# A change to a kernel

A Trainium2 kernel in raw Bass. Each change is traced through the code before it is run; then its result is given, and at the end why.

## The inputs

From the reference program:

~~~python
D_MODEL = 1024
BATCH = 1
SEQ = 512
DEPTH = 1
CHUNK = 64
QBLK = 128
A_QBLK = CHUNK
HEAD_DIM = 64
A_HEADS = 8
A_DIM = A_HEADS * HEAD_DIM
IDX_HEADS = 8
IDX_DIM = 64
TOPK_MAX = 256
B_HEADS = 8
B_DIM = B_HEADS * HEAD_DIM
C_HEADS = 4
C_HEAD_DIM = 128
C_DIM = C_HEADS * C_HEAD_DIM
N_MEM = 256
N_BRANCH = 3
D_FF = ((8 * D_MODEL // 3 + 255) // 256) * 256
REL_BUCKETS = 32
REL_MAX_DIST = 128
EPS = 1e-6
SPLIT_SIZES = (A_DIM, A_DIM, A_DIM, IDX_HEADS * IDX_DIM, IDX_DIM, IDX_HEADS,
               B_DIM, B_DIM, B_DIM, C_DIM, N_BRANCH * D_MODEL)
N_IN = sum(SPLIT_SIZES)
DEPTH_2 = 2
N_A = DEPTH_2 // 2
N_B = DEPTH_2 - N_A
PLE_DIM = 256
ROPE_THETA = 10000.0
A_HEADS_2 = 4
A_DQK = 128
A_DV = 256
A_QK = A_HEADS_2 * A_DQK
A_VW = A_HEADS_2 * A_DV
A_CONV = 4
A_CHUNK = 64
A_COLS = 2 * A_QK + 3 * A_VW + 2 * A_HEADS_2
B_KV_HEADS = 4
B_HD = 128
DILATED_GROUPS = ((128, 1), (512, 4), (2048, 16))
B_GROUPS = len(DILATED_GROUPS)
B_QW = B_GROUPS * B_KV_HEADS * B_HD
def setup_inputs(seed=0):
    out = dict(first_inputs(seed))
    for name, value in second_inputs(seed + 1).items():
        if name != "x":
            out[name + "_2"] = value
    return out
def setup_inputs(seed=0):
    import zlib
    import numpy as np
    out = dict(_drawn_inputs(seed))
    spreads = {}
    factors = {'b_gate': 8.0,
     'g_mem': 8.0,
     'g_mix_post': 3.319,
     'g_ffn_pre': 3.147,
     'g_ffn_post': 4.719,
     'hnorm_a_2': 3.598,
     'norm_kv_2': 8.0,
     'knorm_2': 8.0,
     'norm_b_2': 8.0,
     'qnorm_b_2': 8.0,
     'ple_norm_2': 7.307}
    for name, (base, spread) in spreads.items():
        noise = np.random.default_rng([zlib.crc32(name.encode()), seed]).standard_normal(out[name].shape)
        drawn = base * np.exp(spread * noise) if base else spread * noise
        out[name] = __import__('jax').numpy.asarray(drawn.astype(out[name].dtype))
    for name, factor in factors.items():
        out[name] = (out[name] * factor).astype(out[name].dtype)
    return out
~~~

## The kernel

This version passes the check below. Parts that the changes do not touch are left out, as marked.

~~~python
from contextlib import ExitStack
import math
import numpy as np
import concourse.bass as bass
from concourse import mybir
F32 = mybir.dt.float32
F32R = mybir.dt.float32r
ALU = mybir.AluOpType
ACT = mybir.ActivationFunctionType
AX_X = mybir.AxisListType.X
ds = bass.ds
P = 128
S = 512
# ... lines 14 to 16 left out
SLAB = 2048
# ... lines 18 to 30 left out
STAGES = [("mk", 2), ("mv", 2), ("cq", 2), ("ik", 1), ("iq", 2), ("aqk", 4), ("av", 2), ("bqk", 4),
# ... lines 32 to 37 left out
BASE, EV_A, EV_V, COUNT = {}, {}, {}, dict(STAGES)
def _number_stages():
    g = a = v = 0
    for name, n in STAGES:
        BASE[name], EV_A[name], EV_V[name] = g, a, v
# ... lines 43 to 59 left out
DILATED_ORDER = (1, 2, 0)
# ... lines 61 to 107 left out
def head_and_tile(n):
    return 2 * (n // 8) + n % 2, n % 8 // 2
N_VEC = 12
LAG_T, LAG_OUT = 3, 4
BESIDE_C = [("iq", 0, 0, 5), ("iq", 1, 5, 8), ("aqk", 0, 13, 7)]
BESIDE_A = [("bqk", s, 8 * s, 8) for s in range(4)]
SCORE_STEPS = [6, 7, 8, 9, 10, 11, 14, 15, 16, 17, 18, 19]
IK_W = 72
# ... lines 116 to 124 left out
def score_bank(j):
    return 2 if j < 6 else 0
# ... lines 127 to 143 left out
def _program(nc, A, ctx):
    SB0 = 16512
    ARENA = 115
    def place(name, kib, words, dtype=F32, parts=P):
        return nc.alloc_sbuf_tensor_at(name, [parts, words], dtype, offset=SB0 + int(kib * 1024))
    def arena(name, kib, words, dtype=F32, parts=P):
        return place(name, ARENA + kib, words, dtype, parts)
    def sem(name):
        return ctx.enter_context(nc.semaphore(name))
    resid = place("resid", 0, NT * D)
    R3 = resid[:].rearrange("p (t d) -> p t d", t=NT)
    raw = place("raw", 16, 2 * SLAB)
    w_hi = place("w_hi", 32, 2 * SLAB, F32R)
    w_lo = place("w_lo", 48, 2 * SLAB, F32R)
    h_hi = place("h_hi", 64, KD * S, F32R)
    h_lo = place("h_lo", 80, KD * S, F32R)
    sq = place("sq", 96, len(SQ) * P)
    dil = place("dil", 99.5, 4 * P)
    rope = place("rope", 104.5, NT * 128)
    gain_row = place("gain_row", 108.5, D)
    col = place("col", 112.5, V_ROWS)
    SMALL = [113.0]
    def small(name, words):
        t = place(name, SMALL[0], words)
# ... lines 168 to 201 left out
    iq_stack, ik_hi, ik_low = place("iq_stack", 0, 8 * S, F32R), arena("ik_hi", 24, S, F32R), arena("ik_low", 16, S, F32R)
    relu = arena("relu", 74, 4 * S)
    iw_row = arena("iw_row", 26, S, parts=8)
    masks, work = arena("masks", 48, PACK), arena("work", 53, PACK)
    bqk_hi, bqk_lo = arena("bqk_hi", 16, 8 * S, F32R), place("bqk_lo", 0, 8 * S, F32R)
    yb_hi, yb_lo = arena("yb_hi", 16, 4 * S, F32R), arena("yb_lo", 24, 4 * S, F32R)
    bv = arena("bv", 63, NT * HALF)
    stick_a = [arena(f"stick_a{n}", k, PACK) for n, k in enumerate((71, 82, 48, 53))]
    sp_hi, sp_lo = arena("sp_hi", 87, PACK, F32R), arena("sp_lo", 58, PACK, F32R)
    stacked = [place("stacked0", 104.5, 3 * S, F32R), arena("stacked1", 76, 3 * S, F32R)]
    sums_r = place("sums_r", 103.5, 2 * P, F32R)
    aqkT = arena("aqkT", 32, 8 * S)
    ya_hi, ya_lo = arena("ya_hi", 32, 4 * S, F32R), arena("ya_lo", 40, 4 * S, F32R)
    av = arena("av", 58, NT * HALF)
    onehot = arena("onehot", 54, SPAN, parts=BUCKETS)
    rel_sb = arena("rel_sb", 57, 8, parts=BUCKETS)
    bias_row = arena("bias_row", 60, SPAN, parts=8)
# ... lines 219 to 225 stand in the diff
    term, summed = arena("term", 84, S), arena("summed", 86, S)
    rows_out = arena("rows_out", 0, ROW)
    f_hi, f_lo = arena("f_hi", 0, NF * S, F32R), arena("f_lo", 44, NF * S, F32R)
    ff_sig, ff_prod = arena("ff_sig", 88, S), arena("ff_prod", 90, S)
    y_hi, y_lo = [ya_hi, yb_hi, yc_hi], [ya_lo, yb_lo, yc_lo]
    qk2T = arena("qk2T", 0, KD * S)
    V1W = 257
    v1 = arena("v1", 16, NT * 4 * V1W)
    o2, z2 = arena("o2", 33, ROW), arena("z2", 49, ROW)
    conv = [arena(f"conv{a}", 65 + 2 * a, S) for a in range(2)]
    convsig = [arena(f"convsig{a}", 69 + 2 * a, S) for a in range(2)]
    decay = [arena("decay0", 65, PACK), place("decay1", 99.5, PACK)]
    wts = [arena("wts0", 70, PACK), place("wts1", 85, PACK)]
    rows4 = [arena(n, 75 + 2 * i, S, parts=4) for i, n in enumerate(["i_row", "f_row", "nf_row", "a_row", "m_row", "em_row"])]
    i_row, f_row, nf_row, a_row, m_row, em_row = rows4
    m_all = [arena(f"m_all{h}", 75 + 2 * h, S) for h in range(3)] + [place("m_all3", 106.5, S)]
    y2_hi, y2_lo = arena("y2_hi", 0, KD * S, F32R), arena("y2_lo", 65, KD * S, F32R)
    ple_proj, ple_gate = arena("ple_proj", 33, ROW), arena("ple_gate", 49, ROW)
    p_rows = place("p_rows", 64, NT * 256)
    pT_hi, pT_lo = place("pT_hi", 68, 2 * S, F32R), place("pT_lo", 72, 2 * S, F32R)
# ... lines 246 to 257 left out
    k3R = place("k3_residues", 101.5, 4 * S)
# ... lines 259 to 264 left out
    prob3T = [place(f"prob3T{a}", k, S) for a, k in enumerate((80, 82, 86))]
    prob_y = place("prob_y", 84, S)
    y3_hi, y3_lo = place("y3_hi", 64, 4 * S, F32R), place("y3_lo", 72, 4 * S, F32R)
    banks = ctx.enter_context(nc.psum_tensor("banks", [P, 8, 512], F32))
# ... lines 269 to 283 left out
    ev_a, ev_v = sem("emptied_by_scalar"), sem("emptied_by_vector")
# ... lines 285 to 291 left out
    x_mm, x_relu, x_acc = sem("index_mm"), sem("index_relu"), sem("index_acc")
    at_log, at_neg, at_exp, at_norm = sem("logits"), sem("logits_negated"), sem("exponents"), sem("probs")
    at_tr, at_trc, at_out, at_hi, at_lo = (sem(n) for n in ("probs_T", "probs_T_copied", "attn_out", "attn_hi", "attn_lo"))
# ... lines 295 to 300 left out
    st_z, st_ln, st_sp, st_r, st_a, st_am, st_pv, st_hi, st_lo = (sem(n) for n in (
        "stick_z", "stick_ln", "stick_sp", "stick_r", "stick_a", "stick_masked", "stick_pv", "stick_hi", "stick_lo"))
    cv, cv_sig = sem("conv_done"), sem("conv_sig")
    merge_step, ffn_step = sem("merge_step"), sem("ffn_step")
    lo_merged, lo_ffn, cv_mul = sem("merged_lo_made"), sem("ffn_lo_made"), sem("conv_first_silu")
    iw_T, iw_made = sem("index_weights_T"), sem("index_weights")
    m_abs, m_rows, m_colT, m_cols = (sem(n) for n in ("gate_rows_ln", "gate_rows", "gate_cols_T", "gate_cols"))
    m_s, m_e, m_em, m_w, m_out, m_h, m_ss, m_ms, m_rs, m_y = (sem(n) for n in (
        "mlstm_s", "mlstm_decay", "mlstm_masked", "mlstm_w", "mlstm_out", "mlstm_h", "mlstm_ss", "mlstm_ms", "mlstm_rs", "mlstm_y"))
    v1_ones = sem("v1_ones")
    rp_pow = sem("rope_k_pow")
    rp_sq, rp_ms, rp_rs, rp_done, rp_T, rp_Tc = (sem(n) for n in (
        "rope_squares", "rope_ms", "rope_rs", "rope_done", "rope_T", "rope_T_copied"))
    v_out, v_in = sem("values_out"), sem("values_by_residue_in")
    k_turned = sem("keys_by_residue")
    dl_log, dl_min, dl_exp, dl_sum = (sem(n) for n in ("dilated_logits", "dilated_minima", "dilated_exps", "dilated_far_sums"))
    sx_out, sx_in = sem("statistics_out"), sem("statistics_in")
# ... lines 318 to 324 stand in the diff
    def slot_of(tensor, slot, words=SLAB):
        return tensor[:, slot * SLAB:slot * SLAB + words]
    def wait_tile(eng, stage, t, c=0):
        if t < NT - 1:
            eng.wait_ge(tile_done, (NT - 1) * (GROUP_NO[stage] + c) + t + 1)
        else:
            eng.wait_ge(slab_used, BASE[stage] + COUNT[stage] // GROUPS[stage] * (c + 1))
    def stick_at(h):
        return 1024 + 1536 * (h % 2)
    LATER, FIRST = slice(512, PACK), slice(0, 512)
    def diagonals(buf):
        return [buf[:, 0:1024].rearrange("p (t c) -> p t c", t=2)[:, :, 0:P],
                buf[:, TILE_AT[3]:TILE_AT[3] + 2 * P].rearrange("p (t c) -> p t c", t=2)]
    def squares_no(norm, t, pre):
        return SQUARES[norm] + ((3, 4, 7, 8) if pre else (1, 2, 5, 6))[t]
    def near_at(h, t):
        return near[h][:, (2 * t - 1) * P if t else 0:(2 * t + 1) * P]
    def unit_of(u):
        x, far_unit, n = u // 16, 1 - u % 16 // 8, u % 8
        return x, far_unit, 2 * x + n // 4, n % 4
    def stat_at(buf, u, s):
        x, far_unit, h, i = unit_of(u)
        at_ = 4 * (4 * far_unit + i) + 2 * s + h % 2
        return buf[x][:, at_:at_ + 1]
    def share_at(h, far_unit, i):
        at_ = 2 * (4 * far_unit + i) + h % 2
        return w_share[h // 2][:, at_:at_ + 1]
    def logit_bank(pair):
        return 6 + pair % 2 if pair < 4 else pair % 4
    def far_unit_no(u):
# ... lines 355 to 359 left out
    def _(sp):
# ... lines 361 to 369 left out
        def load(stage, pieces, first=0, count=None, unroll=2):
            def body(i, s, j):
# ... lines 372 to 374 left out
                for dst, src in pieces(slot, s, j):
                    sp.dma_start(dst, src).then_inc(slab_in[slot], 16)
            over_slabs(sp, stage, body, first, count, unroll)
        def columns(w, c0, rows=D, width=256):
            kt = rows // P
            def pieces(slot, s, j):
                dst = slot_of(raw, slot, kt * width).rearrange("p (k c) -> p k c", k=kt)
                src = w[:, ds(c0 + width * j, width)].rearrange("(k p) c -> p k c", p=P)
                return [(dst[:, q:q + kt // 2], src[:, q:q + kt // 2]) for q in (0, kt // 2)]
            return pieces
        def load_wide(stage, w, order=(0, 1, 2)):
            per = COUNT[stage] // WIDE[stage]
            for s in range(COUNT[stage]):
                g = BASE[stage] + s
                c, row = order[s // per], s % per * HALF
                dst = slot_of(raw, g % 2).rearrange("p (k c) -> p k c", k=4)
                sp.wait_ge(lo_made, g - 1)
                for q in (0, 2):
                    sp.dma_start(dst[:, q:q + 2], w[row + q * P:row + (q + 2) * P, HALF * c:HALF * (c + 1)].rearrange("(k p) c -> p k c", p=P)
# ... lines 394 to 398 left out
        def index_pieces(slot, s, j):
            dst = slot_of(raw, slot, KD * IK_W).rearrange("p (k c) -> p k c", k=KD)
            src = w_in[:, C_IK:C_IK + IK_W].rearrange("(k p) c -> p k c", p=P)
            return [(dst[:, q:q + 4], src[:, q:q + 4]) for q in (0, 4)]
# ... lines 403 to 413 left out
        load("iq", columns(w_in, C_IQ))
# ... lines 415 to 418 left out
        def stack(h):
            pair, rows, at_ = h // 2, slice(64 * (h % 2), 64 * (h % 2) + 64), stacked[h % 2]
            if h == 0:
                sp.wait_ge(ev_a, EV_A["bqk"] + 3)
# ... lines 423 to 425 left out
            if h == 4:
                sp.wait_ge(ev_a, EV_A["bqk"] + 4)
# ... lines 428 to 430 left out
            blocks = at_[:].bitcast(F32).rearrange("p (b n) -> p b n", b=3)
            hi, lo = (x[rows, :].bitcast(F32).rearrange("p (b n) -> p b n", b=8) for x in (bqk_hi, bqk_lo))
            q, k = pair, 4 + pair
# ... lines 434 to 461 left out
        def ffn_pieces(slot, s, j):
            dst = slot_of(raw, slot).rearrange("p (b k c) -> p b k c", b=2, k=KD)
            return [(dst[:, b], A["w_ffn_in"][:, ds(b * D_FF + j * P, P)].rearrange("(k p) c -> p k c", p=P)) for b in range(2)]
        load("ffn_in", ffn_pieces)
        load("ffn_out", full_rows(A["w_ffn_out"]))
        def gate_pieces(slot, s, j):
            dst = slot_of(raw, slot, KD * P).rearrange("p (k c) -> p k c", k=KD)
            return [(dst[:, :, 32 * b:32 * b + 4], A["w_in_a_2"][:, 4096 + 4 * b:4100 + 4 * b].rearrange("(k p) c -> p k c", p=P))
# ... lines 470 to 480 left out
        sp.wait_ge(ev_a, EV_A["kv3"] + 2)
# ... lines 482 to 505 left out
    def _(pool):
# ... lines 507 to 578 left out
        for g in range(BASE["iq"], BASE["aqk"] + 2):
            for quarter in range(4):
                lo_quarter(g, quarter, iq_lo if g == BASE["iq"] else None)
# ... lines 582 to 584 left out
        for u in range(32):
            h, t = head_and_tile(u)
# ... lines 587 to 668 left out
    def _(pe):
        def mm(out, lhsT, rhs, start, stop, **kw):
            return pe.matmul(out, lhsT, rhs, start=start, stop=stop, **kw)
        def mm3(out, l_hi, l_lo, r_hi, r_lo, start, stop):
            mm(out, l_hi, r_hi, start, False)
            mm(out, l_hi, r_lo, False, False)
            return mm(out, l_lo, r_hi, False, stop)
# ... lines 676 to 697 left out
        def wait_slab(stage, i, s, j, unroll=2, whole=True):
            g, slot, _ = at(BASE[stage], i, s, unroll)
            for ev, table, share in ((ev_a, EV_A, 0), (ev_v, EV_V, 1)):
# ... lines 701 to 733 left out
        def gemm_T(stage, x_hi, x_lo, kt=KD, tok=S, first=0, count=None, after=None, whole=True):
# ... lines 735 to 746 left out
        def gemm_wide(stage, c, x_hi, x_lo, half, kt=KD, ready=None, bank_free=None, between=None, after_tile=None):
            per = kt // 4
            for s in range(per):
# ... lines 750 to 754 left out
                for t in range(NT):
                    if s == 0 and bank_free is not None:
                        bank_free(t)
                    for k in range(4 * s, 4 * s + 4):
                        if t == 0 and ready is not None:
                            ready(k)
                        at_ = slice(k * S + t * P, k * S + (t + 1) * P)
                        ins = mm3(banks[:, 4 * half + t, :], x_hi[:, at_], x_lo[:, at_], hi[:, k % 4, :], lo[:, k % 4, :], k == 0, k == kt - 1)
# ... lines 763 to 770 left out
        def gemm_rows(stage, x_hi, x_lo, kt=KD, tok=S, width=256, first=0, count=None, after=None, between=None, whole=True, begun=0):
            def body(i, s, j, ready=None):
# ... lines 773 to 777 left out
                for t, k in order[begun:]:
# ... lines 779 to 781 left out
                    at_ = slice(k * tok + t * P, k * tok + (t + 1) * P)
                    if t == 0 and ready is not None:
                        ready(k)
                    ins = mm3(banks[:, 2 * slot + b, c * width:(c + 1) * width], x_hi[:, at_], x_lo[:, at_],
# ... lines 786 to 789 left out
        mm(banks[0:8, 2, 0:512], rel_sb[:], onehot[:, 0:512], True, True)
        mm(banks[0:8, 3, 0:SPAN - 512], rel_sb[:], onehot[:, 512:SPAN], True, True).then_inc(bias_mm, 1)
# ... lines 792 to 809 left out
        mm(banks[:, 4, 0:N_MEM], const("nones"), root_diag[:], True, True).then_inc(root_row, 1)
# ... lines 811 to 830 left out
        def products_beside(beside, step):
            for stage, s, b, k in in_step(beside, step):
                slot = (BASE[stage] + s) % 2
                in_pieces = (stage, s) == ("iq", 0)
                if b == k == 0:
                    wait_slab(stage, 0, s, s, whole=not in_pieces)
                if in_pieces and b == 0 and k in (0, 2, 4):
                    pe.wait_ge(iq_lo, k // 2 + 1)
                if in_pieces and b == 0 and k == 6:
                    pe.wait_ge(lo_made, BASE["iq"] + 1)
# ... lines 841 to 852 left out
        pe.wait_ge(ev_a, EV_A["ik"])
        pe.wait_ge(ev_v, EV_V["ik"])
        U_C, U_A, U_D = 0, 16, 48
        for step in range(16 + LAG_OUT):
            if step < 16:
                h, t = divmod(step, 4)
                attn_logits(U_C + step, lambda u: mm(banks[:, 4 + u % 2, 0:N_MEM], cqT[:, h * S + t * P:h * S + (t + 1) * P],
                                                     mkT[:, h * N_MEM:(h + 1) * N_MEM], True, True))
            if 0 <= step - LAG_T < 16:
                u = step - LAG_T
                attn_transposes(U_C + u, prob[(U_C + u) % 4], 2)
            if step >= LAG_OUT:
                u = step - LAG_OUT
                h, t = divmod(u, 4)
                pe.wait_ge(at_trc, U_C + u + 1)
                if u == 0:
                    pe.wait_ge(iw_made, 1)
                if t == 0 and h >= 1:
                    pe.wait_ge(at_lo, h)
                for m in range(2):
                    ins = mm(banks[:, 7, t * P:(t + 1) * P], mv[:, m * HALF + h * P:m * HALF + (h + 1) * P],
                             probT[(U_C + u) % 2][:, m * P:(m + 1) * P], m == 0, m == 1)
                ins.then_inc(at_out, 1)
            if step == 1:
                pe.wait_ge(ev_v, EV_V["ik"] + 1)
                for t in range(NT):
# ... lines 879 to 886 stand in the diff
                    queries = iq_stack[:, (2 * pair + b) * S + t * P:(2 * pair + b) * S + (t + 1) * P]
                    mm(banks[:, score_bank(j) + b, 0:(t + 1) * P], queries, ik_low[:, 0:(t + 1) * P], True, False)
                    mm(banks[:, score_bank(j) + b, 0:(t + 1) * P], queries, ik_hi[:, 0:(t + 1) * P], False, True).then_inc(x_mm, 1)
            if step == 13:
                pe.wait_ge(x_relu, 12)
            products_beside(BESIDE_C, step)
        pe.wait_ge(x_relu, 24)
        gemm_T("aqk", h_hi, h_lo, first=1, count=3)
        gemm_rows("av", h_hi, h_lo)
        def pair_logits(n):
            pe.wait_ge(at_neg, U_A + n)
            for m in (n, n + 1):
                h, t = head_and_tile(m)
                rows = slice(64 * (m % 2), 64 * (m % 2) + 64)
                w = (t + 1) * P
                mm(banks[:, 4 + m % 2, 0:w], aqkT[rows, (h // 2) * S + t * P:(h // 2) * S + (t + 1) * P],
                   aqkT[rows, (4 + h // 2) * S:(4 + h // 2) * S + w], True, True).then_inc(at_log, 1)
        def pair_outputs(n):
            pe.wait_ge(at_trc, U_A + n + 2)
            if n == 0:
                pe.wait_ge(ev_a, EV_A["bqk"])
                pe.wait_ge(ev_v, EV_V["bqk"])
            pair, t = n // 8, n % 8 // 2
            if t == 0:
                pe.wait_ge(at_lo, 4 + pair)
            for kt in range(t + 1):
# ... lines 913 to 919 stand in the diff
            slot = wait_slab("bv", 0, 0, 0)
            hi, lo = (slot_of(w, slot).rearrange("p (k c) -> p k c", k=KD) for w in (w_hi, w_lo))
# ... lines 922 to 927 stand in the diff
                first_rows_of_bv(*((0, 3), (3, 6), (6, 8))[step - 33])
# ... lines 929 to 935 stand in the diff
            return (slot_of(w, slot, 12 * P).rearrange("p (k c) -> p k c", k=12) for w in (w_hi, w_lo))
        def gate_logits(slot, bank, first, stop):
            hi, lo = gate_weights(slot)
            for k in range(first, stop):
                ins = mm3(banks[:, bank, :], hi[:, k], lo[:, k], h_hi[:, k * S:(k + 1) * S], h_lo[:, k * S:(k + 1) * S], k == 0, k == KD - 1)
            return ins
        def gate_up(slot, bank, s, first, stop):
            hi, lo = gate_weights(slot)
            for k in range(first, stop):
                ins = mm3(banks[:, bank, :], hi[:, KD + k], lo[:, KD + k], y_hi[s % 3][:, k * S:(k + 1) * S],
                          y_lo[s % 3][:, k * S:(k + 1) * S], k == 0, k == 3)
            return ins
        def gate_slab(i, s):
            slot = wait_slab("gate", i, s, s + 6 * i, 6)
            gate_logits(slot, 2 * slot, 0, KD)
            gate_up(slot, 2 * slot + 1, s, 0, 4).then_inc(slab_used, 1)
# ... lines 952 to 969 left out
        def stick_z_mm(h, tiles):
            q_hi, q_lo, keys = (stacked[h % 2][:, n * S:(n + 1) * S] for n in range(3))
            pe.wait_ge(st_in[h % 2], 64 * (h // 2 + 1))
            for kt in tiles:
                mm(stick_tiles(h)[kt], keys[:, kt * P:(kt + 1) * P], q_hi[:, kt * P:], kt != 3, False, skip_group_check=True)
                ins = mm(stick_tiles(h)[kt], keys[:, kt * P:(kt + 1) * P], q_lo[:, kt * P:], False, False, skip_group_check=True)
            ins.then_inc(st_z, 1)
        def stick_sums(h, part, pairs):
            for jt, kt in pairs:
                off = (kt - jt) * P
                ins = mm(stick_tiles(h)[jt][:, off:], sums_r[:, 0:P] if jt == kt else sums_r[:, P:2 * P],
                         part[:, TILE_AT[kt]:TILE_AT[kt] + TILE_N[kt]], False, part is sp_lo and kt == NT - 1, skip_group_check=True)
            return ins
        def stick_pair(p):
# ... lines 984 to 986 left out
            for kt in range(NT):
                for b in range(2):
                    h = 2 * p + b
                    ins = mm(banks[64 * b:64 * b + 64, 0, kt * P:], bv[:, kt * HALF + h * 64:kt * HALF + (h + 1) * 64],
                             stick_a[h % 4][:, TILE_AT[kt]:TILE_AT[kt] + TILE_N[kt]], kt == 0, kt == NT - 1, skip_group_check=True)
            ins.then_inc(st_pv, 1)
        def first_stick_z():
            pe.wait_ge(at_lo, 8)
            pe.wait_ge(ev_a, EV_A["bv"] + 1)
# ... lines 996 to 1002 left out
        for step in range(1, 8 + 2):
# ... lines 1004 to 1009 left out
            if step == 3:
                pe.wait_ge(ev_a, EV_A["gate"])
# ... lines 1012 to 1048 left out
        def gemm_whole(stage, x_hi, x_lo, ready=None, ahead_of_last=None):
# ... lines 1050 to 1055 left out
            for s, products in turns:
# ... lines 1057 to 1059 left out
                for q, t in products:
# ... lines 1061 to 1067 left out
                    elif s == 0 and (q, t) == (0, 0):
                        wait_emptied(EV_A[stage], EV_V[stage])
                    at_ = slice(k * S + t * P, k * S + (t + 1) * P)
                    for half in range(2):
                        c = slice(half * 512, half * 512 + 512)
                        ins = mm3(banks[:, 2 * t + half, :], x_hi[:, at_], x_lo[:, at_], hi[:, q, c], lo[:, q, c],
# ... lines 1074 to 1087 left out
        def by_halves(name, slabs):
            for half, t0 in (("A", 0), ("B", 2)):
# ... lines 1090 to 1093 left out
                for n, (bank, blocks, weights_of, made) in enumerate(slabs):
                    for b, k in [(b, k) for k0 in (0, 4) for b in range(blocks) for k in range(k0, k0 + 4)]:
# ... lines 1096 to 1101 left out
                        at_ = slice(k * S + c.start, k * S + c.stop)
                        ins = mm3(banks[:, bank + b, c], weights_of(w_hi, b, k), weights_of(w_lo, b, k), h_hi[:, at_], h_lo[:, at_],
# ... lines 1104 to 1134 left out
        wait_emptied(EV_A["v2"], EV_V["v2"])
        gemm_wide("v2", 1, h_hi, h_lo, 0)
        for c in range(2):
            wait_emptied(EV_A["v2"] + 2 * (c + 1), EV_V["v2"] + 2 * (c + 1))
# ... lines 1139 to 1146 left out
        def head_logits(h):
            for kt in range(NT):
                ins = mm(flat[:, TILE_AT[kt]:TILE_AT[kt] + TILE_N[kt]], qk2T[:, (4 + h) * S + kt * P:(4 + h) * S + (kt + 1) * P],
                         qk2T[:, h * S + kt * P:(h + 1) * S], kt != 3, kt in (0, 2, 3), skip_group_check=True)
            ins.then_inc(m_s, 1)
        gemm_wide("z2", 0, h_hi, h_lo, 0, bank_free=lambda t: pe.wait_ge(ev_a, EV_A["o2"] + 4 + t + 1))
        gemm_wide("z2", 1, h_hi, h_lo, 1, after_tile={(0, 0): gate_columns, (1, 2): lambda: head_logits(0)})
        for step in range(1, 4 + 1):
# ... lines 1155 to 1157 left out
            if step >= 1:
                h = step - 1
                if step == 1:
                    pe.wait_ge(ev_a, EV_A["wout2"])
# ... lines 1162 to 1166 left out
                for t in range(NT):
                    if h:
                        pe.wait_ge(m_h, 4 * (h - 1) + t + 1)
                    for kt in range(t + 1):
                        off = TILE_AT[kt] + (t - kt) * P
                        ins = mm(banks[:, 4 + t, 0:V1W], wts[h % 2][:, off:off + P], v1[:, (4 * kt + h) * V1W:(4 * kt + h + 1) * V1W], kt == 0, kt == t)
# ... lines 1173 to 1182 left out
        def gated_addition(g_name, gate_stage, plain_stage, p_hi, p_lo, between=None):
            def rows_ahead(first, count):
                for k in range(first, first + count):
                    bank = transposed_bank(g_name, k)
                    emptied, table = (ev_v, EV_V) if bank % 2 else (ev_a, EV_A)
# ... lines 1188 to 1191 left out
            wait_emptied(EV_A[gate_stage], EV_V[gate_stage])
            gemm_wide(gate_stage, 0, h_hi, h_lo, 0, ready=transposed_ahead(g_name, rows_of(xs), begun=True))
            gemm_wide(gate_stage, 1, h_hi, h_lo, 1, between=between)
        def columns_0():
            pe.wait_ge(r_cols, 4)
            pe.wait_ge(ev_a, EV_A["pg0"] + 4)
            transposes("kv3", rows_of(resid), 4)
        def columns_1():
            pe.wait_ge(r_cols, 8)
            pe.wait_ge(ev_a, EV_A["kv3"])
# ... lines 1202 to 1228 left out
        wait_emptied(EV_A["q3"], EV_V["q3"])
# ... lines 1230 to 1247 left out
        def pair_of_logits(pair):
            bank = logit_bank(pair)
            for b in range(2):
                x, far_unit, h, i = unit_of(2 * pair + b)
                c0 = 256 * b
                if far_unit:
                    for w in (1, 2):
                        ins = mm(banks[:, bank, c0 + (w - 1) * P:c0 + w * P], q3T[:, (4 * w + h) * S + i * P:(4 * w + h) * S + (i + 1) * P],
                                 k3R[:, h * S + i * P:h * S + (i + 1) * P], True, True)
                else:
                    k0 = max(0, (i - 1) * P)
                    ins = mm(banks[:, bank, c0:c0 + (i + 1) * P - k0], q3T[:, h * S + i * P:h * S + (i + 1) * P],
# ... lines 1260 to 1271 left out
        for pair in (2, 3):
            pe.wait_ge(dl_min, 2 * (pair - 2) + 2)
            pair_of_logits(pair)
# ... lines 1275 to 1277 left out
        for pair in range(4, 16):
            if pair < 8:
                free(pair - 4)
            else:
                pe.wait_ge(dl_min, 2 * (pair - 4) + 2)
            pair_of_logits(pair)
            if pair == 5:
                pe.wait_ge(dl_min, 8)
            if pair % 2:
                n = pair // 2 - 2
# ... lines 1288 to 1301 left out
        def head_outputs(group):
# ... lines 1303 to 1305 left out
            if n < 2:
# ... lines 1307 to 1313 left out
                for t in (2 * n, 2 * n + 1):
                    for kt in range(max(0, t - 1), t + 1):
                        ins = mm(out[:, t * P:(t + 1) * P], v3[:, kt * HALF + h * P:kt * HALF + (h + 1) * P], probs[:, m * P:(m + 1) * P],
                                 t == 0, False, skip_group_check=True)
                        m += 1
            else:
# ... lines 1320 to 1322 left out
                for c in range(4):
                    ins = mm(rows[:, :, c], v3R[:, c * HALF + h * P:c * HALF + (h + 1) * P], probs[:, c * P:(c + 1) * P],
                             False, c == 3, skip_group_check=True)
# ... lines 1326 to 1328 left out
        def head_products(k, tiles):
            pe.wait_ge(lo_made, g + 1)
            pe.wait_ge(at_lo, 8 + k + 1)
            for t in tiles:
                at_ = slice(k * S + t * P, k * S + (t + 1) * P)
                ins = mm3(banks[:, t, :], y3_hi[:, at_], y3_lo[:, at_], out_hi[:, k, :], out_lo[:, k, :], k == 0, k == 3)
# ... lines 1335 to 1362 left out
    def _(act):
# ... lines 1364 to 1397 left out
        def to_T(dst, tok=S, scale=1.0, shift=0):
            def empty(i, s, j, slot):
                act.activation(dst[:, ds((2 * j + shift) * tok, tok)], banks[:, 2 * slot, 0:tok], ACT.Copy, scale=scale).then_inc(ev_a, 1)
            return empty
        def to_rows(dst, width, tiles=NT):
            rows = dst[:].rearrange("p (t d) -> p t d", d=width)
# ... lines 1404 to 1407 left out
        def sigmoid_T(dst):
            def empty(i, s, j, slot):
                act.activation(dst[:, ds(2 * j * S, 2 * S)], flat[:, 1024 * slot:1024 * slot + 1024], ACT.Sigmoid).then_inc(ev_a, 1)
            return empty
        def sigmoid_rows(dst):
            rows = dst[:].rearrange("p (t d) -> p t d", d=D)
# ... lines 1414 to 1432 left out
        def sigmoid_group(stage, c, half, dst):
            for t in range(NT):
                wait_tile(act, stage, t, c)
                act.activation(dst[:, t * D + 512 * c:t * D + 512 * c + 512], banks[:, 4 * half + t, :], ACT.Sigmoid).then_inc(ev_a, 1)
        def load_p(layer):
            act.dma_start((p_rows, p_rows2)[layer][:].rearrange("p (t d) -> p t d", t=NT), A["p_2"][layer].rearrange("(t p) d -> p t d", p=P)).then_inc(ld_p, 16)
        def half_hi(name, gain, first, tiles):
            c = slice(0, 256) if name[-1] == "A" else slice(256, 512)
            for k in range(first, tiles):
                act.wait_ge(t_done, TR[name] + k + 1)
                act.activation(h_hi[:, k * S + c.start:k * S + c.stop], banks[:, transposed_bank(name, k), c], ACT.Copy,
                               scale=col[:, gain + k:gain + k + 1]).then_inc(t_hi, 1)
        def transposed_hi(name, tiles, gain, dst, tok=S, first=0):
            for k in range(first, tiles):
                n = TR[name] + k
                act.wait_ge(t_done, n + 1)
                scale = 1.0 if gain is None else col[:, gain + k:gain + k + 1]
                act.activation(dst[:, k * tok:(k + 1) * tok], banks[:, transposed_bank(name, k), 0:tok], ACT.Copy, scale=scale).then_inc(t_hi, 1)
        def exponents(u, buf, n):
# ... lines 1452 to 1461 stand in the diff
            g = BASE[stage] + s
            at_ = (g % 2) * SLAB
            if g >= 2:
                act.wait_ge(slab_used, g - 1)
            if g:
                act.wait_ge(slab_in[g % 2], 32 * (g // 2 + 1))
            else:
                act.wait_ge(first_rows, 16)
            act.activation(w_hi[:, at_:at_ + SLAB // 2], raw[:, at_:at_ + SLAB // 2], ACT.Copy).then_inc(first_half_hi, 1)
            if g:
                act.activation(w_hi[:, at_ + SLAB // 2:at_ + SLAB], raw[:, at_ + SLAB // 2:at_ + SLAB], ACT.Copy).then_inc(hi_made, 1)
        first_halves("mk", 0)
        act.wait_ge(col_made, 2)
        transposed_hi("mem", 4, V_GAIN["mem"], memT_hi, N_MEM)
        act.wait_ge(slab_in[0], 32)
        act.activation(w_hi[:, SLAB // 2:SLAB], raw[:, SLAB // 2:SLAB], ACT.Copy).then_inc(hi_made, 1)
# ... lines 1478 to 1513 left out
                split_hi(0, stage, s)
        def index_keys(i, s, j, slot):
            act.activation(ik_hi[0:64, :], banks[0:64, 2 * slot, :], ACT.Copy)
            act.activation(ik_hi[64:128, :], banks[0:64, 2 * slot, :], ACT.Copy).then_inc(ev_a, 1)
        def index_queries(i, s, j, slot):
            for b in range(2):
                for r in range(2):
                    h, rows = 4 * s + 2 * b + r, slice(64 * r, 64 * r + 64)
                    ins = act.activation(iq_stack[rows, h * S:(h + 1) * S], banks[rows, 2 * slot + b, :], ACT.Copy)
                if b == 0:
                    ins.then_inc(iq_first_hi, 1)
            ins.then_inc(ev_a, 1)
        def index_relus(step):
            for j, pair, t in score_pairs(step):
                act.wait_ge(x_mm, 2 * j + 2)
                if j >= 2:
                    act.wait_ge(x_acc, 2 * j - 2)
                for b in range(2):
                    at_ = 2 * (j % 2) + b
                    act.activation(relu[:, at_ * S:at_ * S + (t + 1) * P], banks[:, score_bank(j) + b, 0:(t + 1) * P], ACT.Relu,
                                   scale=0.125).then_inc(x_relu, 1)
        each_slab("ik", index_keys)
        empty_c = {("iq", 0): index_queries, ("iq", 1): index_queries, ("aqk", 0): to_T(aqkT, scale=0.125)}
        for step in range(16 + LAG_OUT):
            index_relus(step - 1)
            if 0 <= step - LAG_T < 16:
                u = U_C + step - LAG_T
                copy_probs(u, probT[u % 2], N_MEM)
            if step < 16:
                exponents(U_C + step, prob[(U_C + step) % 4], N_MEM)
            if (step - LAG_OUT) % 4 == 3 and step >= LAG_OUT:
                h = (step - LAG_OUT) // 4
                act.wait_ge(at_out, U_C + 4 * h + 4)
                act.activation(yc_hi[:, h * S:(h + 1) * S], banks[:, 7, :], ACT.Copy).then_inc(at_hi, 1)
            beside(BESIDE_C, step, empty_c)
        index_relus(15 + LAG_OUT)
        beside(BESIDE_C, 16 + LAG_OUT, empty_c)
        act.wait_ge(x_acc, 24)
        act.wait_ge(bias_out, 16)
        act.dma_start(bias[:].rearrange("p (h j) -> p h j", h=8), bass.AP(scratch, 1, [[1, P], [SPAN, 8], [1, S]])).then_inc(ld_bias, 16)
        each_slab("aqk", to_T(aqkT, scale=0.125), 1, 1)
        each_slab("aqk", to_T(aqkT), 2, 2)
        each_slab("av", to_rows(av, HALF))
        def stick_hi(i, s, j, slot):
            for b in range(2):
                ins = act.activation(bqk_hi[:, (2 * s + b) * S:(2 * s + b + 1) * S], banks[:, 2 * slot + b, :], ACT.Copy,
                                     scale=0.125 if s < 2 else 1.0)
            ins.then_inc(ev_a, 1)
        empty_a = {("bqk", s): stick_hi for s in range(4)}
# ... lines 1563 to 1569 stand in the diff
                pair = (step - LAG_OUT) // 8
                act.wait_ge(at_out, U_A + 8 * pair + 8)
                act.activation(ya_hi[:, pair * S:(pair + 1) * S], banks[:, 7, :], ACT.Copy).then_inc(at_hi, 1)
            beside(BESIDE_A, step, empty_a)
        each_slab("bv", to_rows(bv, HALF), 0, 1)
        split_hi(0, "bv", 1)
        act.preload_act_table_set("natural_log_exp_and_others")
        def chained(ins):
            links[0] += 1
            ins.then_inc(chain_a, 1)
            return links[0]
        for step in range(8 + 2):
            if step < 8:
                e = stick_a[step % 4]
                z = flat[:, stick_at(step):stick_at(step) + PACK]
                if step >= 4:
                    act.wait_ge(st_pv, (step - 4) // 2 + 1)
# ... lines 1587 to 1612 left out
            if step >= 3 and step % 2 == 1:
                pair = (step - 3) // 2
                if pair == 3:
                    split_hi(0, "gate", 1, 6)
                act.wait_ge(st_pv, pair + 1)
                act.activation(yb_hi[:, pair * S:(pair + 1) * S], banks[:, 0, :], ACT.Copy).then_inc(st_hi, 1)
# ... lines 1619 to 1743 left out
        for step in range(4 + 2):
# ... lines 1745 to 1816 left out
        def rope_copies(group):
            half = (group + 1) % 2
            for h in range(4):
                n = 4 * group + h
                dst = k3T[:, h * S:(h + 1) * S] if group == 0 else q3T[:, (4 * DILATED_ORDER[group - 1] + h) * S:(4 * DILATED_ORDER[group - 1] + h + 1) * S]
                src = banks[:, 4 * half + h, :]
                if group in (1, 2):
                    dst, src = dst.rearrange("p (c j) -> p j c", c=4), src.rearrange("p (j c) -> p j c", c=4)
                act.wait_ge(rp_T, n + 1)
                act.activation(dst, src, ACT.Copy).then_inc(rp_Tc, 1)
# ... lines 1827 to 1897 left out
    def _(dve):
# ... lines 1899 to 1909 left out
        def to_T(dst, tok=S, scale=1.0):
            def empty(i, s, j, slot):
                dve.tensor_scalar(dst[:, ds((2 * j + 1) * tok, tok)], banks[:, 2 * slot + 1, 0:tok], scale, None, ALU.mult).then_inc(ev_v, 1)
            return empty
        def to_rows(dst, width, tiles=NT):
            rows = dst[:].rearrange("p (t d) -> p t d", d=width)
# ... lines 1916 to 1945 left out
        def scaled_rows(norm, root_no, src, dst, tiles=NT):
            dve.wait_ge(n_rs, root_no)
            for t in range(tiles):
                dve.tensor_scalar(dst[:, t * D:(t + 1) * D], src[:, t * D:(t + 1) * D], root_of(norm, t), None, ALU.mult).then_inc(n_xs, 1)
        def half_lo(name, gain, first, tiles):
            c = slice(0, 256) if name[-1] == "A" else slice(256, 512)
            for k in range(first, tiles):
                at_ = slice(k * S + c.start, k * S + c.stop)
                dve.wait_ge(t_hi, TR[name] + k + 1)
                dve.scalar_tensor_tensor(out=h_lo[:, at_], in0=banks[:, transposed_bank(name, k), c], scalar=col[:, gain + k:gain + k + 1],
                                         in1=h_hi[:, at_].bitcast(F32), op0=ALU.mult, op1=ALU.subtract).then_inc(t_lo, 1)
# ... lines 1957 to 1987 left out
        dve.wait_ge(ev_a, EV_A["mk"] + 2)
# ... lines 1989 to 1998 left out
        each_slab("cq", to_T(cqT))
        scale_c = 128.0 ** -0.5
        def beside(slabs, step, empty):
            for stage, s in slabs_finished(slabs, step):
                dve.wait_ge(slab_used, BASE[stage] + s + 1)
                empty[stage, s](0, s, s, (BASE[stage] + s) % 2)
        def index_weights(i, s, j, slot):
            dve.tensor_scalar(iw_row[:], banks[64:72, 2 * slot, :], 8.0 ** -0.5, None, ALU.mult)
            dve.wait_ge(ev_a, EV_A["ik"] + 1)
            dve.tensor_tensor(ik_low[0:64, :], banks[0:64, 2 * slot, :], ik_hi[0:64, :].bitcast(F32), ALU.subtract)
            dve.tensor_tensor(ik_low[64:128, :], banks[0:64, 2 * slot, :], ik_hi[0:64, :].bitcast(F32), ALU.subtract).then_inc(ev_v, 1)
        def index_queries_low(i, s, j, slot):
            dve.wait_ge(iq_first_hi, s + 1)
            for b in range(2):
                if b:
                    dve.wait_ge(ev_a, EV_A["iq"] + s + 1)
# ... lines 2015 to 2021 stand in the diff
            for j, pair, t in score_pairs(step):
                for b in range(2):
                    h, at_ = 2 * pair + b, 2 * (j % 2) + b
                    r, w = relu[:, at_ * S:at_ * S + (t + 1) * P], iw[:, 8 * t + h:8 * t + h + 1]
                    dve.wait_ge(x_relu, 2 * j + b + 1)
                    if h == 0:
                        dve.wait_ge(iw_made, 1)
                        dve.tensor_scalar(score_row(t), r, w, None, ALU.mult).then_inc(x_acc, 1)
                    else:
                        dve.wait_ge(x_acc, 2 * j + 1 if b else 2 * j - 4)
                        dve.scalar_tensor_tensor(out=score_row(t), in0=r, scalar=w, in1=score_row(t), op0=ALU.mult, op1=ALU.add).then_inc(x_acc, 1)
        each_slab("ik", index_weights)
        empty_c = {("iq", 0): index_queries_low, ("iq", 1): index_queries_low, ("aqk", 0): to_T(aqkT, scale=0.125)}
        for step in range(16 + LAG_OUT):
            index_sums(step - 2)
            if step < 16:
# ... lines 2038 to 2045 left out
            if (step - LAG_OUT) % 4 == 3 and step >= LAG_OUT:
                h = (step - LAG_OUT) // 4
# ... lines 2048 to 2052 left out
        for step in (14, 15):
            index_sums(step + LAG_OUT)
        beside(BESIDE_C, 16 + LAG_OUT, empty_c)
# ... lines 2056 to 2088 left out
        def stick_low(i, s, j, slot):
            dve.wait_ge(ev_a, EV_A["bqk"] + s + 1)
# ... lines 2091 to 2096 left out
        for step in range(32 + LAG_OUT):
            if step < 32:
                u, t = U_A + step, head_and_tile(step)[1]
# ... lines 2100 to 2106 left out
            if 1 <= step <= 32:
                normalise(U_A + step - 1, prob[(U_A + step - 1) % 4], (head_and_tile(step - 1)[1] + 1) * P)
            if (step - LAG_OUT) % 8 == 7 and step >= LAG_OUT:
                pair = (step - LAG_OUT) // 8
                output_lo(5 + pair, banks[:, 7, :], ya_hi, ya_lo, pair)
# ... lines 2112 to 2114 left out
        for step in range(8 + 2):
# ... lines 2116 to 2137 left out
            if step >= 3 and step % 2 == 1:
                pair = (step - 3) // 2
                dve.wait_ge(st_hi, pair + 1)
                dve.tensor_tensor(yb_lo[:, pair * S:(pair + 1) * S], banks[:, 0, :], yb_hi[:, pair * S:(pair + 1) * S].bitcast(F32),
                                  ALU.subtract).then_inc(st_lo, 1)
        def gated(i, s, up=None):
            g, slot, _ = at(BASE["gate"], i, s, 6)
            j, ft, branch = s + 6 * i, 2 * i + s // 3, s % 3
            dve.wait_ge(ev_a, EV_A["gate"] + j + 1)
            dst = summed if branch == 0 else term
            dve.tensor_tensor(dst[:], gate[slot][:], banks[:, 2 * slot + 1, :] if up is None else up, ALU.mult).then_inc(ev_v, 1)
# ... lines 2149 to 2216 left out
        def ffn_product(i, s, j, slot):
            dve.wait_ge(ev_a, EV_A["ffn_in"] + j + 1)
# ... lines 2219 to 2237 left out
        for s in range(COUNT["qk2"]):
# ... lines 2239 to 2250 left out
            for b in range(2):
# ... lines 2252 to 2254 left out
                else:
                    dve.wait_ge(ev_a, EV_A["qk2"] + s + 1)
# ... lines 2257 to 2278 left out
        for c in range(2):
            for t in range(NT):
# ... lines 2281 to 2286 left out
                dve.wait_ge(ev_a, EV_A["z2"] + 4 * c + t + 1)
                part = z2[:, t * D + 512 * c:t * D + 512 * c + 512]
                dve.tensor_tensor(part, banks[:, 4 * c + t, :], part, ALU.mult).then_inc(ev_v, 1)
        for step in range(4 + 2):
# ... lines 2291 to 2322 left out
        def gated_addition(out_stage, g_name, gate_stage, plain_stage):
# ... lines 2324 to 2338 left out
            for j in range(2 * NT):
# ... lines 2340 to 2342 left out
                dve.wait_ge(ev_a, EV_A[gate_stage] + j + 1)
# ... lines 2344 to 2361 left out
        def rope_rows(group):
            dst = k3 if group == 0 else q3[group - 1]
            half = 0 if group == 0 else (group + 1) % 2
            for t in range(NT):
# ... lines 2366 to 2374 left out
                dve.tensor_tensor(dst[:, t * HALF:(t + 1) * HALF], bank, turned[:], ALU.add).then_inc(ev_v, 1)
# ... lines 2376 to 2401 left out
        def silu_of_z3(s):
            part = slice(2 * S, 4 * S) if s else slice(S, 2 * S)
            dve.wait_ge(ev_v, EV_V["z3"] + s + 1)
            dve.wait_ge(ev_a, EV_A["z3"] + s + 1)
# ... lines 2406 to 2516 left out
~~~

## The check

Each version is built for the chip and then run in the instruction-level simulator with its race detector on. The run must end, and the outputs must be finite and agree with the reference within bounds. A version can fail by a data race, a semaphore race, a deadlock, NaN or inf, wrong values, a read of memory that it has not written, or a refusal by the build. The simulator fills memory that was never written with NaN and refuses most reads of bytes that still belong to an earlier tile.

## Change 1, to the kernel above

~~~diff
--- before.py
+++ after.py
@@ -219,7 +219,7 @@
     bias = arena("bias", 66, 8 * S)
     offset = [arena(f"offset{a}", 53 + 2 * a, S) for a in range(2)]
     prob = [arena(f"prob{a}", 82 + 2 * a, S) for a in range(4)]
-    probT = [place(f"probT{a}", 99.5 + 2 * a, S) for a in range(2)]
+    probT = [place("probT0", 99.5, S), place("probT1", 101.5, S), arena("probT2", 90, S), place("probT3", 110.5, S)]
     early_logits, early_up = (place(n, 99.5 + 2 * a, S) for a, n in enumerate(("early_logits", "early_up")))
     merged_hi, merged_lo = arena("merged_hi", 48, KD * S, F32R), arena("merged_lo", 64, KD * S, F32R)
     gate = [arena(f"gate{a}", 80 + 2 * a, S) for a in range(2)]
@@ -318,7 +318,7 @@
     dl_gap, dl_factor = sem("dilated_gaps"), sem("dilated_factors")
     dp_norm, dp_tr, dp_copied, dp_pv = (sem(n) for n in ("dilated_scaled", "dilated_transposed", "dilated_copied", "dilated_outputs"))
     z_first, z_first_sig = sem("first_head_gate"), sem("first_head_gate_sigmoid")
-    iq_lo, iq_first_hi = sem("first_index_query_lo"), sem("index_queries_first_hi")
+    iq_lo, iq_first_hi, iq_first_low = sem("first_index_query_lo"), sem("index_queries_first_hi"), sem("index_queries_first_low")
     seam_lo, rows_made = sem("seam_slab_lo_piece"), sem("projected_rows_gained")
     first_lo = sem("first_slabs_lo")
     out_done = sem("out_done")
@@ -879,8 +879,12 @@
                     ins = pe.transpose(banks[:, 7, 8 * t:8 * t + 8], iw_row[:, t * P:(t + 1) * P], const("ident")[0:8, 0:8])
                 ins.then_inc(iw_T, 1)
             for j, pair, t in score_pairs(step):
-                pe.wait_ge(ev_a, EV_A["iq"] + 1 + pair // 2)
-                pe.wait_ge(ev_v, EV_V["iq"] + 1 + pair // 2)
+                if pair % 2:
+                    pe.wait_ge(ev_a, EV_A["iq"] + 1 + pair // 2)
+                    pe.wait_ge(ev_v, EV_V["iq"] + 1 + pair // 2)
+                else:
+                    pe.wait_ge(iq_first_hi, pair // 2 + 1)
+                    pe.wait_ge(iq_first_low, pair // 2 + 1)
                 if j:
                     pe.wait_ge(x_relu, 2 * j)
                 for b in range(2):
@@ -913,7 +917,7 @@
                 for b in range(2):
                     h = 2 * pair + b
                     ins = mm(banks[64 * b:64 * b + 64, 7, t * P:(t + 1) * P], av[:, kt * HALF + h * 64:kt * HALF + (h + 1) * 64],
-                             probT[b][:, kt * P:(kt + 1) * P], kt == 0, kt == t, skip_group_check=True)
+                             probT[(n + b) % 4][:, kt * P:(kt + 1) * P], kt == 0, kt == t, skip_group_check=True)
                     if kt == t:
                         ins.then_inc(at_out, 1)
         def first_rows_of_bv(k0, k1):
@@ -922,6 +926,8 @@
             for k in range(k0, k1):
                 mm3(banks[:, 2 * slot, 0:256], h_hi[:, k * S:k * S + P], h_lo[:, k * S:k * S + P], hi[:, k, :], lo[:, k, :], k == 0, k == KD - 1)
         for step in range(32 + LAG_OUT):
+            if 6 <= step <= 32 and step % 2 == 0:
+                pair_outputs(step - 6)
             if step < 32 and step % 2 == 0:
                 pair_logits(step)
             if step >= 33:
@@ -929,7 +935,7 @@
             if 0 <= step - LAG_T < 32:
                 u = U_A + step - LAG_T
                 attn_transposes(u, prob[u % 4], head_and_tile(u - U_A)[1] + 1)
-            if step > LAG_OUT and step % 2 == 1:
+            if step >= 33 and step % 2 == 1:
                 pair_outputs(step - LAG_OUT - 1)
             products_beside(BESIDE_A, step)
         def gate_weights(slot):
@@ -1452,10 +1458,10 @@
             act.wait_ge(at_neg, u + 1)
             act.activation(buf[:, 0:n], buf[:, 0:n], ACT.Exp, bias=negmax[:, word_of(u):word_of(u) + 1], scale=-1.0,
                            accum_out=total[:, word_of(u):word_of(u) + 1]).then_inc(at_exp, 1)
-        def copy_probs(u, dst, n, tr=None):
+        def copy_probs(u, dst, n, buffers=2):
             act.wait_ge(at_tr, u + 1)
-            if u >= 2:
-                act.wait_ge(at_out, u - 1)
+            if u >= buffers:
+                act.wait_ge(at_out, u + 1 - buffers)
             act.activation(dst[:, 0:n], banks[:, 6, 0:n], ACT.Copy).then_inc(at_trc, 1)
         U_C, U_A, U_D = 0, 16, 48
         def first_halves(stage, s):
@@ -1563,7 +1569,7 @@
         for step in range(32 + LAG_OUT):
             if 0 <= step - LAG_T < 32:
                 u = U_A + step - LAG_T
-                copy_probs(u, probT[u % 2], (head_and_tile(step - LAG_T)[1] + 1) * P)
+                copy_probs(u, probT[u % 4], (head_and_tile(step - LAG_T)[1] + 1) * P, 4)
             if step < 32:
                 exponents(U_A + step, prob[(U_A + step) % 4], (head_and_tile(step)[1] + 1) * P)
             if (step - LAG_OUT) % 8 == 7 and step >= LAG_OUT:
@@ -2015,7 +2021,7 @@
                 for r in range(2):
                     c, rows, other = slice((4 * s + 2 * b + r) * S, (4 * s + 2 * b + r + 1) * S), slice(64 * r, 64 * r + 64), slice(64 - 64 * r, 128 - 64 * r)
                     ins = dve.tensor_tensor(iq_stack[other, c], banks[rows, 2 * slot + b, :], iq_stack[rows, c].bitcast(F32), ALU.subtract)
-            ins.then_inc(ev_v, 1)
+                ins.then_inc(ev_v if b else iq_first_low, 1)
         def score_row(t):
             return masks[:, ROW_AT[t]:ROW_AT[t] + (t + 1) * P]
         def index_sums(step):
~~~

### Trace

1. The hunks in order:
   - `probT` grows from two to four [128, 512] buffers: 99.5, 101.5, arena 90, 110.5.
   - A semaphore `iq_first_low` is added.
   - The PE's wait before index scores is split by `pair % 2`.
   - `pair_outputs` reads `probT[(n + b) % 4]`.
   - PE calls `pair_outputs(step - 6)` at the start of even steps 6..32.
   - The odd-step call is limited to `step >= 33`.
   - `copy_probs` takes `buffers`.
   - ACT's A loop copies to `probT[u % 4]` with 4 buffers.
   - DVE's `index_queries_low` increments `iq_first_low` after b = 0 and `ev_v` after b = 1.

2. Space. `probT2` at arena 90 covers 205..207 KiB, the same bytes as `ff_prod`; it ends at 16512 + 207·1024 = 228480, below 229376. `prob` ends at arena 90, so they do not touch. `sp_hi` (arena 87, a 5 KiB pack if `PACK` is 1280 words) reaches 92 and does overlap. Is its write ordered after the last `probT2` read? The stick phase starts behind `pe.wait_ge(at_lo, 8)`, which follows all A outputs, so it is. `probT3` at 110.5..112.5 lies in the upper half of `gain_row` (108.5..112.5) and ends where `col` starts. `stacked0` (104.5..110.5) already takes `gain_row`'s lower half later in this layer; the load of `gain_row` is left out, so that point stays unproved.

3. `copy_probs` counts. For unit u with 4 buffers the wait is `at_out >= u - 3`, meaning units 0..u-4 are done, the previous user of slot u % 4. At the phase change there is a question: u = 16 writes `probT[0]`, last read by C unit 14, which needs `at_out >= 15`, but the wait asks only 13. Unit 17 likewise needs 16 and asks 14. ACT at C step 19 has already run `act.wait_ge(at_out, U_C + 4 * h + 4)` with h = 3, that is 16. That earlier wait on the same queue covers both.

4. Output schedule. The even steps 6..32 give n = 0..26; steps 33 and 35 give n = 28 and 30. Every pair is met once, in order. Slots: n = 0 reads 0, 1; n = 2 reads 2, 3; n = 30 reads 2, 3. These match u % 4 since U_A = 16.

5. Does the delay deadlock? `pair_outputs(6)` now opens step 12. ACT at step 11 waits `at_out >= 24`, having already copied unit 8 and made exponents 11. The PE needs `at_trc` for units up to 7 there, already given. Copy u needs outputs through u-4: for u = 8, unit 4, issued at step 10 as n = 4. `pair_logits(12)` needs `at_neg` for units to 11; in DVE's step 11 the logits work precedes `output_lo`. The last group ends at n = 30 in step 35, before ACT's wait for 48. No cycle appears in the printed lines. Bank 7 reuse is still held by `at_lo >= 4 + pair` at t = 0.

6. New index-query waits: data in `iq_stack`. Slab s fills heads 4s + 2b + r, so b = 0 gives heads 4s, 4s+1, which is pair 2s; b = 1 gives pair 2s+1. For even pairs, `iq_first_hi >= pair // 2 + 1` is raised by ACT after r = 1 of b = 0, and `iq_first_low` by DVE after r = 1 of b = 0. ACT and DVE queues are strict FIFO per the Trainium skill on TensorE. Both halves of heads 4s and 4s+1 are therefore present. `ev_v` still rises once per slab. The operand data is covered.

7. What else did the old waits order? `ev_a` and `ev_v` also said the slab's PSUM banks were emptied. Stages number g as mk 0-1, mv 2-3, cq 4-5, ik 6, iq 7-8. With slot = g % 2, iq slab 0 has slot 1, so its products lie in `banks[:, 2 * slot + b]` = banks 2 and 3; slab 1 has slot 0, banks 0 and 1. Scores go to `banks[:, score_bank(j) + b, ...]` with `score_bank(j)` = 2 for j < 6, else 0. So the first scores of each half go straight into the two banks that the slab products occupy.

8. The first trip. `SCORE_STEPS` starts at 6. `score_pairs` is left out, but `dve.wait_ge(x_acc, 2 * j + 1 if b else 2 * j - 4)` places the previous head pair three j's back, and h = 0 waits on no earlier sum, so j = 0 is pair 0. The PE waits `iq_first_hi >= 1` and `iq_first_low >= 1`; `if j:` skips `x_relu`. Then b = 0 writes bank 2, whose readers are done, and b = 1 writes bank 3 columns from 0. At that moment ACT may be on `banks[rows, 2 * slot + 1, :]` (bank 3) for heads 2 and 3, and DVE may not have begun its b = 1 reads, since those wait for `ev_a >= EV_A["iq"] + 1`.

9. Does another PE wait cover it? ACT runs `index_queries` from `beside` at the end of a step. The final call at 20 = 13 + 7 implies a finish step of start + count, so slab 0 is emptied at the end of step 5. At PE step 6, the output for u = 2 needs `at_trc >= 3`, which ACT's step 5 copy raises before that `beside`. The printed `at_norm`-side work and `at_neg` are likewise not tied to b = 1 of the slab. The `wait_slab` of iq slab 1 concerns slot 0, banks 0 and 1. Nothing printed orders the bank 3 write after those reads.

10. Later trips. For j = 1, `x_relu >= 2` comes from ACT behind its own b = 1 reads. For j = 6 (pair 2, banks 0 and 1) the same hole as at j = 0 is in bank 1: `x_relu >= 12` concerns the scores of j < 6, not iq slab 1's second half. The Trainium skill on PSUM says any two different engines on one bank and quadrant must be kept apart by semaphores, and here the PE also overwrites products not yet read.

11. Ranking. The attention half of the change appears sound apart from the unseen `gain_row` load. The index half removes the only order between the b = 1 readers and the PE's score write in bank 3, then bank 1. DVE's b = 1 reads come well after the release, so the conflict should be reported by the race detector before any value is compared.

Verdict before the run: it fails with a data race (chance of passing: 5 in 100).

### Result

The version failed with a data race.

~~~text
PsumBankConflict: PSUM bank conflict (core 0): PE WRITE(banks) and the earlier DVE READ(banks) both use PSUM bank 3, partitions 0-31, and nothing orders them: the earlier instruction is DVE instruction #58 and engine PE is only synchronized with DVE instructions through #57.
Prior Instruction I-10197 : DVE TensorTensor wait:S[emptied_by_scalar]>=8 out=[dt.float32r@iq_stack_90_set+263168:[[4096, 64], [1, 512]]] in=[dt.float32@banks_set+1536:[[4096, 64], [1, 512]], dt.float32@iq_stack_90_set+1024:[[4096, 64], [1, 512]]] op=AluOpType.subtract 
Current Instruction I-1896 :  PE Matmult out=[dt.float32@banks_set+1536:[[4096, 128], [1, 256]]] in=[dt.float32r@ik_low_92_set:[[512, 128], [1, 256]], dt.float32r@iq_stack_90_set+640:[[4096, 128], [1, 128]]] start_tensor_calc=True stop_tensor_calc=False tile_size=(128, 128) tile_position=(0, 0) 
~~~

## Trying a fix

Step 8 found it: DVE #58, waiting `emptied_by_scalar` >= 8, reads bank 3 (1536) at b = 1; PE's head-1 `queries` (640 = 512 + 128) overwrite it. Even pairs need `ev_a` and `ev_v` before the b = 1 write, also in bank 1; b = 0 may stay early.

~~~diff
--- before.py
+++ after.py
@@ -889,4 +889,7 @@
                     pe.wait_ge(x_relu, 2 * j)
                 for b in range(2):
+                    if b and pair % 2 == 0:
+                        pe.wait_ge(ev_a, EV_A["iq"] + 1 + pair // 2)
+                        pe.wait_ge(ev_v, EV_V["iq"] + 1 + pair // 2)
                     queries = iq_stack[:, (2 * pair + b) * S + t * P:(2 * pair + b) * S + (t + 1) * P]
                     mm(banks[:, score_bank(j) + b, 0:(t + 1) * P], queries, ik_low[:, 0:(t + 1) * P], True, False)
~~~

The b = 0 score writes bank 2 or 0, whose readers raised `iq_first_hi` and `iq_first_low`; the b = 1 score now waits for every reader of bank 3 or 1. Both counts were waited for before change 1 just ahead of b = 0, and no reader needs the new scores, so no cycle appears. Space does not change. The main risk is a fault hidden so far: `probT3` over `gain_row`, or an unseen tenant of `probT2`'s bytes. Chance of passing: 80 in 100.

The patched version passed the check.

The run confirms that holding the b = 1 score of an even pair for `ev_a` and `ev_v` closes the reported conflict, with no deadlock or new race; the patched version was not run on a chip. The patch cures the fault. It gives up the early start of that second score, and with it of both relus, since ACT waits for `x_mm` at 2j + 2. The attention half of the change is left as it was.

## Why change 1 failed

The rule is that a matmul's write and another engine's access to the same bank and quadrant must be ordered one way or the other, and that the write must come after the reads of the data it replaces. That its own operands are ready does not give this order. Before the change, the `ev_v` wait ahead of both scores gave that order.

The fault would matter on hardware too. The Trainium skill on PSUM says a TensorE write and a VectorE access in one bank and quadrant at the same time raise `PSUM_COLLISION`, mostly with wrong reads. The matmul may also overwrite products not yet read.

The trace in hindsight. Steps 7 and 8 decided it and hold.

Step 9 is false in "The printed `at_norm`-side work": only the declaration of `at_norm` is printed, and the bodies of `attn_logits` and `attn_transposes` and DVE's C-phase lines after `if step < 16:` are left out, so that sentence rested on unseen lines. Step 11's "well after the release" is a guess; the message shows only that the DVE read is unordered with the PE write.

Step 10's bank 1 hazard at j = 6 is not in the message, which reports bank 3 only; the wait that the patched version adds before b = 1 orders that place too. Its pass also closes, in the simulator, step 2's open `gain_row` doubt and step 5's deadlock question.

To carry over. When a wait is split so that a consumer starts after the first half of a producer's evacuation, check the PSUM banks the consumer writes as well as the operands it reads: the old wait may also have been freeing those banks.
